# A change to a kernel

A Trainium2 kernel in Tile. Each change is traced through the code before it is run; then its result is given, and at the end why.

## The inputs

From the reference program:

~~~python
D_MODEL = 1024
BATCH = 1
SEQ = 512
DEPTH = 2
N_MIXERS = 2
HEAD_DIM = 64
ROPE_THETA = 10000.0
NORM_EPS = 1e-6
NSA_HEADS = 16
NSA_KV_HEADS = 4
CMP_LEN = 32
CMP_STRIDE = 16
CMP_HIDDEN = 256
SLC_LEN = 64
SLC_TOPK = 16
WIN_LEN = 512
FORCE_BONUS = 1e4
SLC_Q_CHUNK = 16
NSA_IN_DIM = NSA_HEADS * HEAD_DIM + 6 * NSA_KV_HEADS * HEAD_DIM + 3 * NSA_HEADS
SWA_HEADS = 16
SWA_KV_HEADS = 2
SWA_WINDOW = 128
SWA_IN_DIM = SWA_HEADS * HEAD_DIM + 2 * SWA_KV_HEADS * HEAD_DIM
Q_BLOCK = 128
D_FF = 2816
CONV_WIDTH = 3
N_A = (DEPTH + 1) // 2
N_B = DEPTH // 2
N_MIXERS_2 = 4
ROPE_THETA_2 = 500000.0
LN_EPS = 1e-5
RMS_EPS = 1e-6
MAX_POS_OFFSET = 4096
DIFF_HEADS = 8
DIFF_HEAD_DIM = 64
FOX_HEADS = 16
FOX_HEAD_DIM = 64
MLA_HEADS = 16
MLA_NOPE = 64
MLA_ROPE = 32
MLA_V = 64
MLA_Q_RANK = 384
MLA_KV_RANK = 256
MOBA_HEADS = 16
MOBA_HEAD_DIM = 64
MOBA_BLOCK = 256
MOBA_TOPK = 3
MOBA_Q_CHUNK = 32
PARTIAL_ROT = 64 // 4
DEEPNORM_ALPHA = (2 * DEPTH) ** 0.25
def setup_inputs(seed=0):
    out = dict(first_inputs(seed))
    for name, value in second_inputs(seed + 1).items():
        if name != "x":
            out[name + "_2"] = value
    return out
def setup_inputs(seed=0):
    import zlib
    import numpy as np
    out = dict(_drawn_inputs(seed))
    spreads = {}
    factors = {'nsa_cmp_pe': 5.905,
     'nsa_gate_b': 3.392,
     'swa_sinks': 2.851,
     'ffn_conv_b': 3.724,
     'norm_mix': 5.32,
     'norm_final': 2.709,
     'diff_lambda_q1_2': 200.0,
     'diff_lambda_q2_2': 8.0,
     'diff_lambda_k2_2': 8.0,
     'diff_subln_g_2': 117.378,
     'ffn_conv_b_2': 8.0,
     'swa_b_o': 8.0,
     'diff_lambda_k1_2': 8.0}
    for name, (base, spread) in spreads.items():
        noise = np.random.default_rng([zlib.crc32(name.encode()), seed]).standard_normal(out[name].shape)
        drawn = base * np.exp(spread * noise) if base else spread * noise
        out[name] = __import__('jax').numpy.asarray(drawn.astype(out[name].dtype))
    for name, factor in factors.items():
        out[name] = (out[name] * factor).astype(out[name].dtype)
    return out
~~~

## The kernel

This version passes the check below. Parts that the changes do not touch are left out, as marked.

~~~python
# ... lines 1 to 3 stand in the diff
import concourse.tile as tile
from concourse import mybir
F32 = mybir.dt.float32
F32R = mybir.dt.float32r
I32 = mybir.dt.int32
AF = mybir.ActivationFunctionType
OP = mybir.AluOpType
AX = mybir.AxisListType
PSUM = bass.MemoryType.PSUM
P = 128
T = 512
D = 1024
KD = 8
NF = 22
BIG = -1.0e30
ALPHA = math.sqrt(2.0)
# ... lines 20 to 25 stand in the diff
    want, live = [None, None], [True, True]
    while live[0] or live[1]:
        ok = [live[i] and (want[i] is None or want[i] in marks) for i in range(2)]
        assert ok[0] or ok[1], want
        if ok[0] and ok[1]:
            i = 0 if done[0] / total[0] <= done[1] / total[1] else 1
# ... lines 32 to 34 left out
        try:
            v = next(gens[i])
# ... lines 37 to 47 left out
    for _ in gen:
# ... lines 49 to 56 left out
    for _, w, u, k in sorted(events):
# ... lines 58 to 78 left out
NCOLS = _n
class Weights:
    def __init__(self, nc, pool, rb, hb):
        self.nc, self.pool, self.rb, self.hb = nc, pool, rb, hb
        self.plan = []
        self.raw, self.split = {}, {}
        self.nl = self.ns = self.nu = 0
    def add(self, ap, pool=False):
        self.plan.append((ap, pool))
    def load(self):
        ap, _ = self.plan[self.nl]
        n = ap.shape[-1]
        t = self.pool.tile([P, 1024], F32, name="wraw", tag="wraw", bufs=self.rb)
        self.nc.sync.dma_start(t[:, :n], ap)
        self.raw[self.nl] = (t, n)
        self.nl += 1
    def _split(self):
        t, n = self.raw.pop(self.ns)
        hi = self.pool.tile([P, 1024], F32R, name="whi", tag="whi", bufs=self.hb)
        lo = self.pool.tile([P, 1024], F32R, name="wlo", tag="wlo", bufs=self.hb)
        self.nc.scalar.copy(hi[:, :n], t[:, :n])
        eng = self.nc.gpsimd if self.plan[self.ns][1] else self.nc.vector
        eng.tensor_tensor(out=lo[:, :n], in0=t[:, :n], in1=hi[:, :n].bitcast(F32), op=OP.subtract)
        self.split[self.ns] = (hi, lo)
# ... lines 103 to 105 left out
    def next(self):
        while self.nl < min(self.rb, len(self.plan)) :
            self.load()
        while self.ns < min(self.nu + self.hb, len(self.plan)):
            self._split()
        r = self.split.pop(self.nu)
# ... lines 112 to 121 stand in the diff
        self.W = Weights(nc, self.wp, 3, 3)
        self.plan()
        c = self.const
        self.x = c.tile([P, KD, T], F32, name="x")
        self.cols = c.tile([P, NCOLS], F32, name="cols")
        self.ident = c.tile([P, P], F32, name="ident")
        self.tri = c.tile([P, T], F32, name="tri")
        self.ones = c.tile([P, 4], F32, name="ones")
        nc.scalar.dma_start(self.cols, I["cols"])
        self.W.load()
        for k in range(KD):
            (nc.sync if k % 2 else nc.scalar).dma_start(self.x[:, k, :], I["xT"][k])
        self.W.load()
        nc.gpsimd.dma_start(self.ident, I["ident"])
        nc.gpsimd.dma_start(self.tri, I["tri"])
# ... lines 137 to 145 stand in the diff
        o = COLS[name] + i
        return self.cols[:, o:o + n]
    def eps(self, e):
        return self.col({1e-6: "eps6", 1e-5: "eps5"}[e])
    def proj(self, ps, h, M=P):
        yield from self.proj_w(ps, h, self.W.next(), M, slice(0, T))
    def proj_w(self, ps, h, w, M, sl):
# ... lines 153 to 161 stand in the diff
        for sl in HALVES:
            for (ps, M), w in zip(todo, ws):
                _run(self.proj_w(ps, h, w, M, sl))
    def split_h(self, h, k, src, g=None):
        nc = self.nc
        hh, hl = h
        if g is None:
            nc.scalar.copy(hh[:, k], src)
            nc.vector.tensor_tensor(out=hl[:, k], in0=src, in1=hh[:, k].bitcast(F32), op=OP.subtract)
        else:
            nc.scalar.activation(hh[:, k], src, AF.Copy, scale=g)
            nc.vector.scalar_tensor_tensor(hl[:, k], src, g, hh[:, k].bitcast(F32), op0=OP.mult, op1=OP.subtract)
    def new_h(self):
        return (self.hp.tile([P, KD, T], F32R, name="hh", tag="hh", bufs=1),
                self.hp.tile([P, KD, T], F32R, name="hl", tag="hl", bufs=1))
    def acc_sq(self, acc, src, first):
        nc = self.nc
        if first:
            nc.scalar.activation(acc, src, AF.Square)
        else:
            s = self.hp.tile([P, T], F32, name="sq", tag="sq", bufs=2)
# ... lines 183 to 190 stand in the diff
        u = self.sm.tile([P, n], F32, name="u" + tag, tag="u" + tag, bufs=2)
# ... lines 192 to 195 left out
        for _ in range(3):
# ... lines 197 to 199 left out
            a = r
# ... lines 201 to 208 stand in the diff
        self.col_sum(acc, ones, tag, ps)
# ... lines 210 to 212 left out
    def rstd_rep(self, acc, eps=1e-6):
        r = self.rstd_of(acc, self.ones[:, 0:2], eps, "t", "n")
        ps = self.replicate(r, "t")
# ... lines 216 to 218 left out
    def softmax_tile(self, ps, W, mask, init, pt, nm, sm):
        nc = self.nc
        nc.vector.tensor_tensor_reduce(out=pt, in0=ps, in1=mask, scale=-0.125, scalar=init,
                                       op0=OP.add, op1=OP.min, accum_out=nm)
        nc.scalar.activation(pt, pt, AF.Exp, bias=nm, scale=-1.0, accum_out=sm)
    def causal_steps(self, qs, slot, kh, kl, st, norm, mask=None, scale=None):
        nc = self.nc
        pt = self.ap.tile([P, 1280], F32, name="pt", tag="pt", bufs=self.npt)
# ... lines 227 to 229 left out
        st["pt"] = pt
        def tiles(ts):
# ... lines 232 to 243 stand in the diff
                    src = ps[:, o:o + W]
                    o += W
                    dst = pt[:, OFF[t]:OFF[t] + W]
                    c = slice(t, t + 1)
                    if mask is None:
                        nc.vector.tensor_tensor_reduce(out=dst, in0=src, in1=self.tri[:, 384 - t * P:512], scale=-0.125,
                                                       scalar=3.0e38, op0=OP.add, op1=OP.min, accum_out=nm[:, c])
                    else:
                        mask(src, t, W, dst, nm[:, c])
                    nc.scalar.activation(dst, dst, AF.Exp, bias=nm[:, c], scale=-1.0, accum_out=sm[:, c])
                cs = slice(ts[-1], ts[0] + 1)
                nc.vector.reciprocal(rc[:, cs], sm[:, cs])
                if scale is not None:
                    nc.vector.tensor_scalar(rc[:, cs], rc[:, cs], scale, None, op0=OP.mult)
                for t in ts:
                    norm(t, pt[:, OFF[t]:OFF[t] + (t + 1) * P], rc[:, t:t + 1])
                return sum(2 * (t + 1) * 54 for t in ts)
            return f
        return [tiles([3]), tiles([2]), tiles([1, 0])]
    def transpose_steps(self, st):
        nc = self.nc
        st["T"] = {}
        def grp(js):
            def f():
# ... lines 268 to 279 stand in the diff
                nc.scalar.copy(hi[:, :w], bank[:, :w])
                nc.vector.tensor_tensor(out=lo[:, :w], in0=bank[:, :w], in1=hi[:, :w].bitcast(F32), op=OP.subtract)
                for j in js:
                    st["T"][j] = (hi, lo, st["T"][j][2])
                return n * 110
            return f
        return [grp([0]), grp([1, 3]), grp([2])]
    def pv_steps(self, st, o, vs, first, last):
        def grp(js, f0, l0):
            def f():
                c = 0
                for j in js:
                    hi, lo, off = st["T"][j]
# ... lines 293 to 301 left out
    def qstack(self, src, psum=False):
        nc = self.nc
        eng = nc.vector if psum else nc.gpsimd
        qs = self.ap.tile([P, 2, T], F32R, name="qs", tag="qs", bufs=self.nqs)
        nc.scalar.copy(qs[0:64, 0], src[0:64])
        nc.scalar.copy(qs[64:128, 1], src[64:128])
        eng.tensor_tensor(out=qs[64:128, 0], in0=src[0:64], in1=qs[0:64, 0].bitcast(F32), op=OP.subtract)
        eng.tensor_tensor(out=qs[0:64, 1], in0=src[64:128], in1=qs[64:128, 1].bitcast(F32), op=OP.subtract)
# ... lines 310 to 315 left out
            kh = self.kv.tile([P, T], F32R, name="kh", tag=self.ktag, bufs=self.nk)
            kl = self.kv.tile([P, T], F32R, name="kl", tag=self.ktag, bufs=self.nk)
# ... lines 318 to 323 left out
    def rope(self, ps, C, S, mask, bias=None):
# ... lines 325 to 339 left out
    def rope_sum(self, ps, C, S, mask, bias=None):
# ... lines 341 to 343 left out
    def plan(self):
        I, W = self.I, self.W
# ... lines 346 to 391 left out
    def prep(self, k, gain):
        xk = self.x[:, k]
        self.split_h(self.h, k, xk, self.col(gain, k))
# ... lines 395 to 398 left out
    def out_first(self, parts, need, each):
        yield ("need", need)
        for m in range(8):
            ps = self.bank("mm")
# ... lines 403 to 426 stand in the diff
    def o_split(self, o):
        nc = self.nc
        oh = self.kv.tile([P, T], F32R, name="oh", tag=self.ktag, bufs=self.nk)
        ol = self.kv.tile([P, T], F32R, name="ol", tag=self.ktag, bufs=self.nk)
        nc.scalar.copy(oh, o)
        nc.vector.tensor_tensor(out=ol, in0=o, in1=oh.bitcast(F32), op=OP.subtract)
        return oh, ol
    def o_merge(self, bank, dst):
# ... lines 435 to 438 left out
    def nsa(self):
        nc, I = self.nc, self.I
        with ExitStack() as st:
            self.kv = st.enter_context(self.tc.tile_pool(name="nsa_kv", bufs=1))
# ... lines 443 to 450 left out
            KC = kv.tile([P, 2, 4, 32], F32R, name="KC")
# ... lines 452 to 458 left out
                self.ap = ap = pre.enter_context(self.tc.tile_pool(name="nsa_hd", bufs=1))
                self.npt, self.nqs = 3, 2
                cm = ap.tile([P, 4, 2, 32], F32R, name="cm")
# ... lines 462 to 485 left out
        def each(m, ps, sl=None):
# ... lines 487 to 489 left out
    def _nsa_pre(self, ap, C, S, VT, gates, KC, VC, mask, K):
        nc, I = self.nc, self.I
# ... lines 492 to 500 left out
        for i in (0, 4, 5, 6, 7):
# ... lines 502 to 509 left out
            else:
                if i < 6:
                    m, s = self.rope(ps, C, S, mask)
                for a in range(2):
                    for par in range(2):
                        src = slice(a * 64, a * 64 + 64)
                        dst = slice(par * 64, par * 64 + 64)
                        if i < 6:
                            nc.vector.tensor_tensor(out=Ek[dst, 2 * (i - 4) + a], in0=m[src, par::2],
                                                    in1=s[src, par::2], op=OP.add)
                        else:
                            nc.vector.tensor_tensor(out=Ev[dst, 2 * (i - 6) + a], in0=ps[src, par::2],
                                                    in1=rep[src, par::2], op=OP.mult)
        banks = [self.bank("mm"), self.bank("mm"), self.bank("o"), self.bank("o")]
        hh, hl = self.h
        for c in range(4):
            wh, wl = self.W.next()
            for j in range(4):
                t = slice(j * P, (j + 1) * P)
# ... lines 529 to 537 stand in the diff
            nc.vector.scalar_tensor_tensor(VT[:, j, :, 64:128], src, r[:, j:j + 1], VT[:, j, :, 0:64].bitcast(F32),
                                           op0=OP.mult, op1=OP.subtract)
        ps = self.bank("mm")
        _run(self.proj(ps, self.h, M=48))
        z = ap.tile([P, T], F32, name="z", tag="rw", bufs=1)[:48]
        nc.vector.tensor_tensor(out=z, in0=ps[:48], in1=rep[:48], op=OP.mult)
        nc.vector.tensor_scalar(z, z, self.col("gateb")[:48], -87.0, op0=OP.add, op1=OP.max)
        nc.scalar.activation(z, z, AF.Exp, scale=-1.0)
        pst = self.bank("t")
        for t in range(4):
            nc.tensor.transpose(pst[:, t * 48:(t + 1) * 48], z[:, t * P:(t + 1) * P], self.ident[:48, :48])
# ... lines 549 to 552 left out
        for n, E in enumerate((Ek, Ev)):
            dst = psh[:124, n * 256:(n + 1) * 256]
            for half in range(2):
# ... lines 556 to 560 left out
                pb = pe.rearrange("p (l a b) -> p l a b", a=1, b=1).to_broadcast([P, 8, 4, 31])
# ... lines 562 to 564 left out
                Bh2 = Bh.rearrange("p l g c -> p l (g c)")
                Bl2 = Bl.rearrange("p l g c -> p l (g c)")
                for c in range(2):
                    wh, wl = self.W.next()
                    for i in range(4):
# ... lines 570 to 578 stand in the diff
        nc.scalar.copy(hx, psh[:124])
        nc.vector.tensor_scalar(hu, hu, 0.044715, 1.0, op0=OP.mult, op1=OP.add)
        nc.vector.tensor_tensor(out=hu, in0=hu, in1=hx, op=OP.mult)
        nc.scalar.activation(hu, hu, AF.Tanh, scale=math.sqrt(2.0 / math.pi))
# ... lines 583 to 585 left out
        for i in range(4):
            nc.tensor.transpose(pst[:, i * 124:(i + 1) * 124], hx[:, i * P:(i + 1) * P], self.ident[:124, :124])
# ... lines 588 to 591 left out
        src = pst[:, :496].rearrange("p (a b) -> p a b", b=124)
# ... lines 593 to 599 left out
        src = psk[:64, :124].rearrange("p (a b) -> p a b", b=31)
# ... lines 601 to 608 left out
        src = psv[:32, :256].rearrange("p (a b) -> p a b", b=64)
# ... lines 610 to 612 left out
    def _nsa_heads(self, ap, K, VT, gates, KC, VC, cm, idr, qs, parts):
# ... lines 614 to 616 left out
        def cmp_scores(p):
            def f():
                g = p // 2
                bank = self.bank("s")
# ... lines 621 to 630 stand in the diff
                nc.vector.tensor_reduce(out=mx, in_=pf, op=OP.max, axis=AX.X)
                nc.vector.tensor_scalar(mx, mx, -1.0e20, None, op0=OP.max)
                cf = pc.rearrange("p t h c -> p (t h) c")
                mb = mx.rearrange("p (a b) -> p a b", b=1).to_broadcast([P, 8, 32])
                nc.vector.tensor_tensor(out=cf, in0=pf, in1=mb, op=OP.subtract)
                nc.scalar.activation(cf, cf, AF.Exp, scale=0.125)
# ... lines 637 to 640 left out
                nc.vector.reciprocal(s2, s2)
                nc.vector.tensor_tensor(out=sc, in0=sc, in1=gates[:, :, 6 * p:6 * p + 6:3], op=OP.mult)
                fb = s2.rearrange("p (a b) -> p a b", b=1).to_broadcast([P, 8, 32])
                nc.gpsimd.tensor_tensor(out=cf, in0=cf, in1=fb, op=OP.mult)
                info["pc", p] = pc
                return 1200
            return f
        def cmp_transpose(p):
# ... lines 649 to 656 stand in the diff
                nc.vector.tensor_tensor(out=lo, in0=bank[:64], in1=hi.bitcast(F32), op=OP.subtract)
                info["pt", p] = (hi, lo)
                return 440
            return f
        def qk(u, go):
            i, b = u // 2, u % 2
            p, a, g = i // 2, i % 2, i // 4
            first = a == 0 and b == 0
            if not go:
                return 4 if first else 3
            st = info[u] = {}
# ... lines 668 to 671 left out
        def tpv(u, go):
            i, b = u // 2, u % 2
            p, a, g = i // 2, i % 2, i // 4
            first = a == 0 and b == 0
# ... lines 676 to 704 left out
    def ffn(self, i, rms, each):
        nc = self.nc
        with ExitStack() as st:
            fp = st.enter_context(self.tc.tile_pool(name=f"ffn{i}", bufs=1))
            gh = fp.tile([P, NF, T], F32R, name="gh")
            gl = fp.tile([P, NF, T], F32R, name="gl")
# ... lines 711 to 713 left out
            for f in range(NF):
# ... lines 715 to 717 left out
                else:
                    _run(self.proj(pa, self.h))
                    if f == 0:
                        _, rep = self.rstd_rep(self.acc)
# ... lines 722 to 732 left out
                nc.scalar.activation(th, y, AF.Tanh, scale=0.5)
# ... lines 734 to 739 left out
                    nc.vector.scalar_tensor_tensor(u, pu, 0.5, y, op0=OP.mult, op1=OP.mult)
# ... lines 741 to 752 stand in the diff
                            ws.append(self.W.next())
# ... lines 754 to 762 stand in the diff
        nc, I = self.nc, self.I
        with ExitStack() as st:
            self.kv = kv = st.enter_context(self.tc.tile_pool(name="swa_kv", bufs=1))
# ... lines 766 to 808 left out
            def first(m, ps):
# ... lines 810 to 813 left out
            def qk(i, go):
# ... lines 815 to 818 left out
                def tiles(ts):
                    def f():
                        if not box:
                            box["pt"] = ap.tile([P, 896], F32, name="pt", tag="pt", bufs=3)
                            box["nm"] = self.sm.tile([P, 4], F32, name="nm", tag="nm", bufs=6)
                            box["sm"] = self.sm.tile([P, 4], F32, name="sm", tag="sm", bufs=6)
# ... lines 825 to 830 stand in the diff
                            q = qs[p][:, a, t * P:(t + 1) * P]
                            src[t] = ps[:, (t % 2) * 256:][:, :W]
# ... lines 833 to 838 stand in the diff
                            d = box["pt"][:, WO[t]:WO[t] + W]
                            self.softmax_tile(src[t], W, wm[:, 256 - W:], nsk[:, i:i + 1], d,
                                              box["nm"][:, t:t + 1], box["sm"][:, t:t + 1])
                        sl = slice(ts[0], ts[-1] + 1)
                        e = e[:, sl]
                        nc.scalar.activation(e, box["nm"][:, sl], AF.Exp, bias=sk[:, i:i + 1])
                        nc.vector.tensor_tensor(out=e, in0=e, in1=box["sm"][:, sl], op=OP.add)
                        nc.vector.reciprocal(e, e)
                        for n, t in enumerate(ts):
                            W = 256 if t else 128
# ... lines 849 to 853 left out
            def tpv(i, go):
# ... lines 855 to 858 left out
                def trans(js):
                    def f():
# ... lines 861 to 863 left out
                        lo = ap.tile([P, T], F32R, name="ptl", tag="ptl", bufs=3)
                        for j in js:
                            box[j] = (hi, lo, n * P)
# ... lines 867 to 875 stand in the diff
                        return n * 110
                    return f
                def pv(js, first):
                    def f():
                        if first:
                            box["o"] = self.bank("o")
                        for j in js:
                            hi, lo, off = box[j]
                            w = 256 if j < 3 else 128
                            for n, part in enumerate((hi, lo)):
# ... lines 886 to 889 left out
                def end():
# ... lines 891 to 906 left out
        self.nc.vector.scalar_tensor_tensor(xm, xm, ALPHA, ps, op0=OP.mult, op1=OP.add)
    def ln_rest(self, i, whole, last=False):
        nc = self.nc
        def each(m, ps, sl=slice(0, T)):
# ... lines 911 to 932 left out
    def layer_norm(self, i, sl, x7, sq7, last):
        nc = self.nc
        ps = self.bank("t")
        ones = self.ones[:, 0:2]
# ... lines 937 to 951 left out
        for c, col in enumerate((r, mu)):
# ... lines 953 to 956 left out
        if not last:
            hh, hl = self.h
        for k in range(KD):
# ... lines 960 to 969 left out
            else:
                nc.vector.tensor_tensor(out=hl[:, k, sl], in0=xk, in1=hh[:, k, sl].bitcast(F32), op=OP.subtract)
    def values_tok(self, evac):
        hh, hl = self.h
        for half in range(2):
            banks = [self.bank("mm"), self.bank("mm"), self.bank("o"), self.bank("o")]
            for c in range(4):
                wh, wl = self.W.next()
                for j in range(4):
                    t = slice(j * P, (j + 1) * P)
# ... lines 980 to 988 stand in the diff
                evac(half, j, banks[j])
    def diff(self):
        nc, I = self.nc, self.I
        with ExitStack() as st:
            self.kv = kv = st.enter_context(self.tc.tile_pool(name="diff_kv", bufs=1))
# ... lines 994 to 999 left out
            with self.tc.tile_pool(name="diff_pre", bufs=1) as pp:
# ... lines 1001 to 1029 left out
            VH, VL = [], []
# ... lines 1031 to 1105 left out
                    of = ap.tile([P, T], F32, name="of", tag="of", bufs=1)
                    nc.vector.scalar_tensor_tensor(of, o(), g08, rr, op0=OP.mult, op1=OP.mult)
                    oh = kv.tile([P, T], F32R, name="oh", tag="vt", bufs=16)
                    ol = kv.tile([P, T], F32R, name="ol", tag="vt", bufs=16)
# ... lines 1110 to 1122 left out
    def fox(self):
        nc, I = self.nc, self.I
        with ExitStack() as st:
            self.kv = kv = st.enter_context(self.tc.tile_pool(name="fox_kv", bufs=1))
# ... lines 1127 to 1200 left out
            def tpv(i, go):
# ... lines 1202 to 1209 left out
                def end():
# ... lines 1211 to 1213 left out
                    if a == 1:
                        oh = kv.tile([P, T], F32R, name="oh", tag="vt", bufs=16)
                        ol = kv.tile([P, T], F32R, name="ol", tag="vt", bufs=16)
# ... lines 1217 to 1222 left out
                return [t[0], t[1], v[0], t[2], v[1], v[2], end]
            def heads():
                return _pipeline(16, qk, tpv, self.lag, lambda i: f"q{i // 2}" if i % 2 == 0 else None,
                                 lambda i: f"pair{i // 2}" if i % 2 else None,
                                 lambda i: f"o{i // 2}" if i % 2 else None)
            _merge(heads(), 16 * 3300.0, gen_b(), 15 * 5184.0 + KA * 8 * 648.0, 3.0 * 3300.0)
            self.new_stage()
            self.out_rest(parts, self.ln_rest(2, False), True)
    def dump(self, i):
        if self.dbg is not None:
# ... lines 1233 to 1238 stand in the diff
        for k in range(KD):
# ... lines 1240 to 1242 left out
        if upto < 2:
# ... lines 1244 to 1246 left out
        if upto < 3:
# ... lines 1248 to 1263 left out
        self.ffn(3, False, self.ln_rest(3, True, last=True))
# ... lines 1265 to 1284 left out
    idx = (lane // 32) * 16 + lane % 16
# ... lines 1286 to 1297 left out
    I = dict(_constants())
# ... lines 1299 to 1313 left out
    q, kc, vc, ks, vs, kw, vw, gt = np.split(w, np.cumsum([1024] + [256] * 6), axis=1)
    ks, kw, kc, q = heads(ks), heads(kw), heads(kc), heads(q)
# ... lines 1316 to 1360 left out
    cols = np.zeros((P, NCOLS), f)
# ... lines 1362 to 1394 left out
    I = {n: nc.dram_tensor(f"in_{n}", a.shape, mybir.dt.from_np(a.dtype), kind="ExternalInput").ap()
         for n, a in arrays.items()}
# ... lines 1397 to 1402 left out
~~~

## The check

Each version is built for the chip and then run in the instruction-level simulator with its race detector on. The run must end, and the outputs must be finite and agree with the reference within bounds. A version can fail by a data race, a semaphore race, a deadlock, NaN or inf, wrong values, a read of memory that it has not written, or a refusal by the build. The simulator fills memory that was never written with NaN and refuses most reads of bytes that still belong to an earlier tile. Tile gives a tile its slot at its first write; tiles of one tag take their slots in the order in which the code first writes them, while other ready work may be reordered; a deadlock over slots is found when the kernel is built.

## Change 1, to the kernel above

~~~diff
--- before.py
+++ after.py
@@ -1,3 +1,4 @@
+import heapq
 import math
 from contextlib import ExitStack
 import concourse.bass as bass
@@ -20,6 +21,309 @@
 OFF = [0, 128, 384, 768]
 HALVES = [slice(0, 256), slice(256, 512)]
 KA = 5
+class View:
+    def __init__(self, tile, ops, p, idx):
+        self.tile, self.ops, self.p, self.idx = tile, ops, p, idx
+    def __getitem__(self, key):
+        key = key if isinstance(key, tuple) else (key,)
+        p0, p1, _ = key[0].indices(self.p[1] - self.p[0])
+        return View(self.tile, self.ops + [("__getitem__", (key,), {})], (self.p[0] + p0, self.p[0] + p1),
+                    self.idx[tuple(key[1:])])
+    def bitcast(self, dt):
+        return View(self.tile, self.ops + [("bitcast", (dt,), {})], self.p, self.idx)
+    def to_broadcast(self, shape):
+        return View(self.tile, self.ops + [("to_broadcast", (shape,), {})], self.p, self.idx)
+    def rearrange(self, pattern, **sizes):
+        left, right = [_axes(s) for s in pattern.split("->")]
+        dims = {}
+        for names, n in zip(left[1:], self.idx.shape):
+            rest, unknown = n, None
+            for a in names:
+                if a in sizes:
+                    rest //= sizes[a]
+                else:
+                    unknown = a
+            for a in names:
+                dims[a] = sizes.get(a, rest) if a != unknown else rest
+        flat = [a for names in left[1:] for a in names]
+        order = [a for names in right[1:] for a in names]
+        x = self.idx.reshape([dims[a] for a in flat]).transpose([flat.index(a) for a in order])
+        x = x.reshape([math.prod(dims[a] for a in names) for names in right[1:]])
+        return View(self.tile, self.ops + [("rearrange", (pattern,), sizes)], self.p, x)
+    def region(self):
+        if self.tile.psum:
+            return (0, P, 0, 1 << 20)
+        return (*self.p, int(self.idx.min()), int(self.idx.max()) + 1)
+    def real(self):
+        a = self.tile.real()
+        for name, args, kw in self.ops:
+            a = getattr(a, name)(*args, **kw)
+        return a
+def _axes(s):
+    out, group = [], None
+    for tok in s.replace("(", " ( ").replace(")", " ) ").split():
+        if tok == "(":
+            group = []
+        elif tok == ")":
+            out.append(group)
+            group = None
+        elif group is None:
+            out.append([tok])
+        else:
+            group.append(tok)
+    return out
+class VTile:
+    def __init__(self, pool, shape, dtype, name, tag, bufs):
+        self.pool, self.shape, self.dtype, self.name, self.bufs = pool, shape, dtype, name, bufs
+        self.tag = pool.tags.setdefault(tag or name, Tag(bufs))
+        self.tagname = tag or name
+        self.psum = pool.space is not None
+        self.order = None
+        self.reads, self.writes, self.users = [], [], 0
+        self.handle = None
+    def real(self):
+        if self.handle is None:
+            self.handle = self.pool.handle.tile(self.shape, self.dtype, name=self.name, tag=self.tagname, bufs=self.bufs)
+        return self.handle
+class Tag:
+    def __init__(self, bufs):
+        self.n = self.next = 0
+        self.free = [0.0] * bufs
+class Pool:
+    def __init__(self, rec, name, bufs, space):
+        self.rec, self.name, self.bufs, self.space = rec, name, bufs, space
+        self.tags, self.handle, self.left, self.after = {}, None, 0, []
+    def tile(self, shape, dtype, name, tag=None, bufs=None):
+        import numpy as np
+        t = VTile(self, shape, dtype, name, tag, bufs or self.bufs)
+        return View(t, [], (0, shape[0]), np.arange(math.prod(shape[1:])).reshape(shape[1:]))
+    def __enter__(self):
+        self.after = list(self.rec.closed)
+        self.rec.pools.append(self)
+        return self
+    def __exit__(self, *a):
+        self.rec.closed.append(self)
+class Op:
+    __slots__ = ("eng", "dur", "late", "deps", "outs", "left", "calls", "key", "first", "last", "pools", "ready", "alt", "start")
+ENGINES = ("tensor", "vector", "scalar", "gpsimd", "sync")
+WRITES = ("out", "accum_out")
+class Engine:
+    def __init__(self, rec, name):
+        self.rec, self.name = rec, name
+    def __getattr__(self, method):
+        def call(*args, **kw):
+            self.rec.record(self.name, method, args, kw)
+        return call
+class Recorder:
+    def __init__(self, nc, tc):
+        self.nc, self.tc = nc, tc
+        self.pools, self.closed, self.ops, self.open_group = [], [], [], None
+        for e in ENGINES:
+            setattr(self, e, Engine(self, e))
+    def tile_pool(self, name, bufs=1, space=None):
+        return Pool(self, name, bufs, space)
+    @staticmethod
+    def _size(v):
+        return v.idx.size if isinstance(v, View) else 0
+    def cost(self, eng, method, args, kw):
+        views = [a for a in list(args) + list(kw.values()) if isinstance(a, View)]
+        out = kw.get("out", args[0] if args else None)
+        n = max([self._size(v) for k, v in list(enumerate(args)) + list(kw.items()) if isinstance(v, View) and k != "accum_out"] + [1])
+        psum = any(v.tile.psum for v in views)
+        cols = sum(1 for k, v in kw.items() if k in ("bias", "scale") and isinstance(v, View))
+        if eng == "tensor":
+            if method == "transpose":
+                return 109.0
+            w = self._size(out)
+            f32 = args[1].tile.dtype == F32 if len(args) > 1 else False
+            return max(w / 2.4 + 2.0, 54.0) * 4.0 if f32 else max(w / 2.4 + 2.0, 107.0 if w <= 128 else 54.0)
+        if eng == "vector":
+            if method == "reciprocal":
+                return (6.0 * n + 66.0) / 0.96
+            if method in ("tensor_scalar", "tensor_copy", "memset") and not psum:
+                return (n / 2.0 + 66.0) / 0.96
+            return (n + 66.0) / 0.96
+        if eng == "scalar":
+            return (n + (64.0 if psum else 112.0)) / 1.2 + 93.0 * cols + (93.0 if "accum_out" in kw else 0.0)
+        if eng == "gpsimd":
+            if method == "tensor_scalar":
+                return 330.0 + n / 1.2
+            if method == "tensor_tensor":
+                return 150.0 + 2.1 * n
+            return 100.0 + 3.4 * n
+        return 60.0
+    def group(self):
+        return _Group(self)
+    def record(self, eng, method, args, kw):
+        if method == "dma_start":
+            dma = True
+        else:
+            dma = False
+        out = kw.get("out", args[0] if args else None)
+        writes = [v for v in (out, kw.get("accum_out")) if isinstance(v, View)]
+        reads = [v for v in list(args) + list(kw.values()) if isinstance(v, View) and all(v is not w for w in writes)]
+        if self.open_group is not None and self.open_group.op is not None:
+            op = self.open_group.op
+            assert op.eng == eng
+        else:
+            op = Op()
+            op.eng, op.dur, op.late, op.deps, op.outs, op.calls = eng, 0.0, 0.0, {}, [], []
+            op.key = len(self.ops)
+            op.first, op.last, op.pools, op.alt, op.ready = [], [], set(), None, 0.0
+            self.ops.append(op)
+            if self.open_group is not None:
+                self.open_group.op = op
+        op.calls.append((eng, method, args, kw))
+        if dma:
+            op.dur += 60.0 if eng == "sync" else 100.0
+            op.late = 2200.0
+            for v in (args[0], args[1]):
+                if isinstance(v, View):
+                    op.late += self._size(v) * 4 * P / 330.0
+                    break
+        else:
+            op.dur += self.cost(eng, method, args, kw)
+        for v in reads:
+            t, r = v.tile, v.region()
+            for o, w in t.writes:
+                if o is not op and _hits(r, w):
+                    op.deps[o.key] = True
+            t.reads.append((op, r))
+        for v in writes:
+            t, r = v.tile, v.region()
+            for o, w in t.writes:
+                if o is not op and _hits(r, w):
+                    op.deps.setdefault(o.key, False)
+            for o, w in t.reads:
+                if o is not op and _hits(r, w):
+                    op.deps.setdefault(o.key, False)
+            t.reads = [(o, w) for o, w in t.reads if o is op or not _covers(r, w)]
+            t.writes = [(o, w) for o, w in t.writes if not _covers(r, w)] + [(op, r)]
+        for v in reads + writes:
+            t = v.tile
+            op.pools.add(t.pool)
+            if t.order is None:
+                t.order = t.tag.n
+                t.tag.n += 1
+                op.first.append(t)
+            if not op.last or t not in op.last:
+                op.last.append(t)
+            t.users += 0 if getattr(t, "lastop", None) is op else 1
+            t.lastop = op
+    def schedule(self, slack=120.0):
+        ops = self.ops
+        for op in ops:
+            for k in op.deps:
+                ops[k].outs.append(op)
+            op.left = len(op.deps)
+            for p in op.pools:
+                p.left += 1
+        left = {id(t): t.users for op in ops for t in op.first}
+        cand = {e: [] for e in ENGINES}
+        free = {e: 0.0 for e in ENGINES}
+        for op in ops:
+            if not op.left:
+                cand[op.eng].append(op)
+        inf = float("inf")
+        def when(op):
+            s = max(free[op.eng], op.ready)
+            for t in op.first:
+                g = t.tag
+                if g.next != t.order or not g.free:
+                    return inf
+                if g.free[0] > s:
+                    s = g.free[0]
+            for p in op.pools:
+                for q in p.after:
+                    if q.left:
+                        return inf
+            return s
+        def pick(e):
+            best, start = None, inf
+            lo = inf
+            seen = []
+            for op in cand[e]:
+                s = when(op)
+                if s < inf:
+                    seen.append((s, op))
+                    lo = min(lo, s)
+            for s, op in seen:
+                if s <= lo + slack and (best is None or op.key < best.key):
+                    best, start = op, s
+            return start, best
+        order, todo = [], len(ops)
+        now = {e: pick(e) for e in ENGINES}
+        dma_free = 0.0
+        while todo:
+            e = min(ENGINES, key=lambda x: now[x][0])
+            start, op = now[e]
+            assert op is not None, "stuck"
+            cand[e].remove(op)
+            end = start + op.dur
+            free[e] = end
+            op.start = start
+            order.append(op)
+            todo -= 1
+            done = end
+            if op.late:
+                done = max(end, dma_free) + op.late
+                dma_free = done - 2200.0
+            for t in op.first:
+                heapq.heappop(t.tag.free)
+                t.tag.next += 1
+            for t in op.last:
+                left[id(t)] -= 1
+                if not left[id(t)]:
+                    heapq.heappush(t.tag.free, done + 130.0)
+            for p in op.pools:
+                p.left -= 1
+            for o in op.outs:
+                raw = o.deps[op.key]
+                if o.eng == e and not op.late:
+                    r = end + (0.0 if e == "tensor" or not raw else 127.0)
+                else:
+                    r = done + (200.0 if "tensor" in (e, o.eng) else 130.0)
+                o.ready = max(o.ready, r)
+                o.left -= 1
+                if not o.left:
+                    cand[o.eng].append(o)
+            now = {x: pick(x) for x in ENGINES}
+        return order
+    def emit(self, order):
+        stack, opened = [], 0
+        for op in order:
+            last = max(self.pools.index(p) for p in op.pools)
+            while opened <= last:
+                p = self.pools[opened]
+                opened += 1
+                while stack and stack[-1][0] in p.after:
+                    stack.pop()[1].__exit__(None, None, None)
+                cm = self.tc.tile_pool(name=p.name, bufs=p.bufs, **({"space": p.space} if p.space else {}))
+                p.handle = cm.__enter__()
+                stack.append((p, cm))
+            for eng, method, args, kw in op.calls:
+                args = [a.real() if isinstance(a, View) else a for a in args]
+                kw = {k: a.real() if isinstance(a, View) else a for k, a in kw.items()}
+                getattr(getattr(self.nc, eng), method)(*args, **kw)
+            args = kw = None
+            for t in op.last:
+                t.users -= 1
+                if not t.users:
+                    t.handle = None
+        while stack:
+            stack.pop()[1].__exit__(None, None, None)
+class _Group:
+    def __init__(self, rec):
+        self.rec, self.op = rec, None
+    def __enter__(self):
+        assert self.rec.open_group is None
+        self.rec.open_group = self
+    def __exit__(self, *a):
+        self.rec.open_group = None
+def _hits(a, b):
+    return a[0] < b[1] and b[0] < a[1] and a[2] < b[3] and b[2] < a[3]
+def _covers(a, b):
+    return a[0] <= b[0] and b[1] <= a[1] and a[2] <= b[2] and b[3] <= a[3]
 def _merge(gen_a, ta, gen_b, tb, lead=0.0):
     marks = set()
     gens, total, done = [gen_a, gen_b], [ta, tb], [lead, 0.0]
@@ -112,10 +416,12 @@
         self.nu += 1
         return r
 class Kernel:
-    lag = 0.6
+    lag = 1.0
+    nbanks = dict(mm=2, s=2, t=2, o=2)
     def __init__(self, ctx, tc, I, out, dbg=None):
-        self.ctx, self.tc, self.nc, self.I, self.out, self.dbg = ctx, tc, tc.nc, I, out, dbg
-        nc = self.nc
+        self.ctx, self.I, self.out, self.dbg = ctx, I, out, dbg
+        self.nc = nc = Recorder(tc.nc, tc)
+        tc = self.tc = nc
         self.const = ctx.enter_context(tc.tile_pool(name="const", bufs=1))
         self.ps = ctx.enter_context(tc.tile_pool(name="ps", bufs=2, space=PSUM))
         self.wp = ctx.enter_context(tc.tile_pool(name="wp", bufs=1))
@@ -137,9 +443,14 @@
         nc.vector.memset(self.ones[:, 0:2], 1.0 / D)
         nc.vector.memset(self.ones[:, 2:4], 1.0 / P)
     def bank(self, tag):
-        return self.ps.tile([P, T], F32, name="b" + tag, tag=tag, bufs=2)
+        return self.ps.tile([P, T], F32, name="b" + tag, tag=tag, bufs=self.nbanks[tag])
     def mm(self, out, l, r, start, stop):
         self.nc.tensor.matmul(out, l, r, start=start, stop=stop)
+    def mm3(self, out, w, a, start, stop):
+        with self.nc.group():
+            self.mm(out, w[0], a[0], start, False)
+            self.mm(out, w[1], a[0], False, False)
+            self.mm(out, w[0], a[1], False, stop)
     def table(self, name):
         self.nc.scalar.preload_act_table_set(name)
     def col(self, name, i=0, n=1):
@@ -153,9 +464,7 @@
         wh, wl = [a[:, :KD * M].rearrange("p (k m) -> p k m", k=KD) for a in w]
         hh, hl = h
         for k in range(KD):
-            self.mm(ps[:M, sl], wh[:, k], hh[:, k, sl], k == 0, False)
-            self.mm(ps[:M, sl], wl[:, k], hh[:, k, sl], False, False)
-            self.mm(ps[:M, sl], wh[:, k], hl[:, k, sl], False, k == KD - 1)
+            self.mm3(ps[:M, sl], (wh[:, k], wl[:, k]), (hh[:, k, sl], hl[:, k, sl]), k == 0, k == KD - 1)
             yield 648
     def proj_halves(self, todo, h):
         ws = [self.W.next() for _ in todo]
@@ -183,8 +492,9 @@
             nc.scalar.activation(s, src, AF.Square)
             nc.vector.tensor_tensor(out=acc, in0=acc, in1=s, op=OP.add)
     def col_sum(self, src, ones, name, ps):
-        for i in range(4):
-            self.mm(ps[:, 2 * i:2 * i + 2], src[:, i * P:(i + 1) * P], ones, True, True)
+        with self.nc.group():
+            for i in range(4):
+                self.mm(ps[:, 2 * i:2 * i + 2], src[:, i * P:(i + 1) * P], ones, True, True)
     def rsqrt(self, v, n, tag):
         nc = self.nc
         y = self.sm.tile([P, n], I32, name="y" + tag, tag="y" + tag, bufs=2)
@@ -201,8 +511,9 @@
         return r
     def replicate(self, col, tag, out=None):
         ps = self.bank(tag)
-        for i in range(4):
-            self.mm(ps[:, i * P:(i + 1) * P], col[:, i:i + 1].to_broadcast([P, P]), self.ident, True, True)
+        with self.nc.group():
+            for i in range(4):
+                self.mm(ps[:, i * P:(i + 1) * P], col[:, i:i + 1].to_broadcast([P, P]), self.ident, True, True)
         return ps
     def rstd_of(self, acc, ones, eps, bank, tag):
         ps = self.bank(bank)
@@ -232,12 +543,13 @@
             def f():
                 ps = self.bank("s")
                 o = 0
-                for t in ts:
-                    W = (t + 1) * P
-                    q = qs()[:, slot, t * P:(t + 1) * P]
-                    self.mm(ps[:, o:o + W], q, kh()[:, :W], True, False)
-                    self.mm(ps[:, o:o + W], q, kl()[:, :W], False, True)
-                    o += W
+                with nc.group():
+                    for t in ts:
+                        W = (t + 1) * P
+                        q = qs()[:, slot, t * P:(t + 1) * P]
+                        self.mm(ps[:, o:o + W], q, kh()[:, :W], True, False)
+                        self.mm(ps[:, o:o + W], q, kl()[:, :W], False, True)
+                        o += W
                 o = 0
                 for t in ts:
                     W = (t + 1) * P
@@ -268,12 +580,13 @@
                 bank = self.bank("t")
                 pt = st["pt"]
                 n = 0
-                for j in js:
-                    st["T"][j] = (None, None, n * P)
-                    for t in range(j, 4):
-                        nc.tensor.transpose(bank[:, n * P:(n + 1) * P],
-                                            pt[:, OFF[t] + j * P:OFF[t] + (j + 1) * P], self.ident)
-                        n += 1
+                with nc.group():
+                    for j in js:
+                        st["T"][j] = (None, None, n * P)
+                        for t in range(j, 4):
+                            nc.tensor.transpose(bank[:, n * P:(n + 1) * P],
+                                                pt[:, OFF[t] + j * P:OFF[t] + (j + 1) * P], self.ident)
+                            n += 1
                 hi = self.ap.tile([P, T], F32R, name="pth", tag="pth", bufs=3)
                 lo = self.ap.tile([P, T], F32R, name="ptl", tag="ptl", bufs=3)
                 w = n * P
@@ -403,24 +716,19 @@
             wh, wl = [a[:, :KA * P].rearrange("p (k m) -> p k m", k=KA) for a in self.W.next()]
             for k in range(KA):
                 oh, ol = parts[k]
-                self.mm(ps, wh[:, k], oh, k == 0, False)
-                self.mm(ps, wl[:, k], oh, False, False)
-                self.mm(ps, wh[:, k], ol, False, k == KA - 1)
+                self.mm3(ps, (wh[:, k], wl[:, k]), (oh, ol), k == 0, k == KA - 1)
                 yield 648
             each(m, ps)
     def out_rest(self, parts, each, halves=False):
         n = KD - KA
         for c in range(4):
             wh, wl = [a[:, :2 * n * P].rearrange("p (m k c) -> p m k c", m=2, k=n) for a in self.W.next()]
-            banks = [self.bank("mm"), self.bank("mm")]
             for sl in (HALVES if halves and c == 3 else [slice(0, T)]):
                 for i in range(2):
-                    ps = banks[i]
+                    ps = self.bank("mm" if sl.start == 0 else "o")
                     for k in range(n):
                         oh, ol = parts[KA + k]
-                        self.mm(ps[:, sl], wh[:, i, k], oh[:, sl], k == 0, False)
-                        self.mm(ps[:, sl], wl[:, i, k], oh[:, sl], False, False)
-                        self.mm(ps[:, sl], wh[:, i, k], ol[:, sl], False, k == n - 1)
+                        self.mm3(ps[:, sl], (wh[:, i, k], wl[:, i, k]), (oh[:, sl], ol[:, sl]), k == 0, k == n - 1)
                     each(2 * c + i, ps, sl)
     def add_first(self, m, ps):
         self.nc.vector.tensor_tensor(out=self.x[:, m], in0=ps, in1=self.x[:, m], op=OP.add)
@@ -529,9 +837,7 @@
                 for kk in range(2):
                     k = 2 * c + kk
                     a, b = wh[:, kk * T:(kk + 1) * T], wl[:, kk * T:(kk + 1) * T]
-                    self.mm(banks[j], hh[:, k, t], a, k == 0, False)
-                    self.mm(banks[j], hh[:, k, t], b, False, False)
-                    self.mm(banks[j], hl[:, k, t], a, False, k == 7)
+                    self.mm3(banks[j], (hh[:, k, t], hl[:, k, t]), (a, b), k == 0, k == 7)
         for j in range(4):
             src = banks[j].rearrange("p (s d) -> p s d", d=64)
             nc.scalar.activation(VT[:, j, :, 0:64], src, AF.Copy, scale=r[:, j:j + 1])
@@ -570,9 +876,7 @@
                         l = 4 * c + i
                         a, b = wh[:, i * 256:(i + 1) * 256], wl[:, i * 256:(i + 1) * 256]
                         first, last = half == 0 and l == 0, half == 1 and l == 7
-                        self.mm(dst, Bh2[:, l], a, first, False)
-                        self.mm(dst, Bh2[:, l], b, False, False)
-                        self.mm(dst, Bl2[:, l], a, False, last)
+                        self.mm3(dst, (Bh2[:, l], Bl2[:, l]), (a, b), first, last)
         hx = ap.tile([P, T], F32, name="hx", tag="rm", bufs=2)[:124]
         hu = ap.tile([P, T], F32, name="hu", tag="rs", bufs=1)[:124]
         nc.scalar.activation(hu, psh[:124], AF.Square)
@@ -621,10 +925,11 @@
                 ps = bank[:, :256].rearrange("p (t h c) -> p t h c", t=4, h=2)
                 self.mm(bank[:, :256], idr, cm.rearrange("p t h c -> p (t h c)"), True, False)
                 for t in range(4):
-                    for h in range(2):
-                        q = qs[p][:, h, t * P:(t + 1) * P]
-                        self.mm(ps[:, t, h], q, KC[:, 0, g], False, False)
-                        self.mm(ps[:, t, h], q, KC[:, 1, g], False, t == 3 and h == 1)
+                    with nc.group():
+                        for h in range(2):
+                            q = qs[p][:, h, t * P:(t + 1) * P]
+                            self.mm(ps[:, t, h], q, KC[:, 0, g], False, False)
+                            self.mm(ps[:, t, h], q, KC[:, 1, g], False, t == 3 and h == 1)
                 pc = ap.tile([P, 4, 2, 32], F32, name="pc", tag="pc", bufs=2)
                 mx = self.sm.tile([P, 8], F32, name="mx", tag="mx", bufs=2)
                 pf = ps.rearrange("p t h c -> p (t h) c")
@@ -649,8 +954,9 @@
             def f():
                 pc = info.pop(("pc", p))
                 bank = self.bank("t")
-                for t in range(4):
-                    nc.tensor.transpose(bank[:64, t * P:(t + 1) * P], pc[:, t].rearrange("p h c -> p (h c)"), self.ident)
+                with nc.group():
+                    for t in range(4):
+                        nc.tensor.transpose(bank[:64, t * P:(t + 1) * P], pc[:, t].rearrange("p h c -> p (h c)"), self.ident)
                 hi = ap.tile([P, T], F32R, name="pch", tag="pth", bufs=3)[:64]
                 lo = ap.tile([P, T], F32R, name="pcl", tag="ptl", bufs=3)[:64]
                 nc.scalar.copy(hi, bank[:64])
@@ -741,12 +1047,12 @@
                 nc.scalar.copy(gh[:, f], u)
                 nc.vector.tensor_tensor(out=gl[:, f], in0=u, in1=gh[:, f].bitcast(F32), op=OP.subtract)
             for m in range(8):
-                ps = self.bank("mm")
                 if m == 0:
                     self.new_stage()
                 ws = []
                 halves = m == 7 and not rms
                 for sl in (HALVES if halves else [slice(0, T)]):
+                    ps = self.bank("mm" if sl.start == 0 else "o")
                     f = 0
                     for i, n in enumerate((8, 7, 7)):
                         if len(ws) < 3:
@@ -754,9 +1060,7 @@
                         wh, wl = ws[i]
                         for c in range(n):
                             a, b = wh[:, c * P:(c + 1) * P], wl[:, c * P:(c + 1) * P]
-                            self.mm(ps[:, sl], a, gh[:, f, sl], f == 0, False)
-                            self.mm(ps[:, sl], b, gh[:, f, sl], False, False)
-                            self.mm(ps[:, sl], a, gl[:, f, sl], False, f == NF - 1)
+                            self.mm3(ps[:, sl], (a, b), (gh[:, f, sl], gl[:, f, sl]), f == 0, f == NF - 1)
                             f += 1
                     each(m, ps, sl)
     def swa(self):
@@ -825,6 +1129,8 @@
                         c = 0
                         ps = self.bank("s")
                         src = {}
+                        grp = nc.group()
+                        grp.__enter__()
                         for t in ts:
                             lo = max(t - 1, 0) * P
                             W = (t + 1) * P - lo
@@ -833,6 +1139,7 @@
                             self.mm(src[t], q, K[g][0][:, lo:lo + W], True, False)
                             self.mm(src[t], q, K[g][1][:, lo:lo + W], False, True)
                             c += 2 * W / 2.4
+                        grp.__exit__()
                         e = self.sm.tile([P, 4], F32, name="es", tag="es", bufs=4)
                         for t in ts:
                             W = 256 if t else 128
@@ -867,9 +1174,10 @@
                             blocks = [box["pt"][:, WO[j] + (128 if j else 0):][:, :P]]
                             if j < 3:
                                 blocks.append(box["pt"][:, WO[j + 1]:WO[j + 1] + P])
-                            for b in blocks:
-                                nc.tensor.transpose(bank[:, n * P:(n + 1) * P], b, self.ident)
-                                n += 1
+                            with nc.group():
+                                for b in blocks:
+                                    nc.tensor.transpose(bank[:, n * P:(n + 1) * P], b, self.ident)
+                                    n += 1
                         w = n * P
                         nc.scalar.copy(hi[:, :w], bank[:, :w])
                         nc.vector.tensor_tensor(out=lo[:, :w], in0=bank[:, :w], in1=hi[:, :w].bitcast(F32), op=OP.subtract)
@@ -980,9 +1288,7 @@
                     for kk in range(2):
                         k = 2 * c + kk
                         a, b = wh[:, kk * T:(kk + 1) * T], wl[:, kk * T:(kk + 1) * T]
-                        self.mm(banks[j], hh[:, k, t], a, k == 0, False)
-                        self.mm(banks[j], hh[:, k, t], b, False, False)
-                        self.mm(banks[j], hl[:, k, t], a, False, k == 7)
+                        self.mm3(banks[j], (hh[:, k, t], hl[:, k, t]), (a, b), k == 0, k == 7)
                 if half == 0 and c == 0:
                     yield
             for j in range(4):
@@ -1233,6 +1539,11 @@
             for k in range(KD):
                 self.nc.sync.dma_start(self.dbg[i, k], self.x[:, k])
     def build(self, upto=9):
+        self.stages(upto)
+        order = self.nc.schedule()
+        with self.nc.tc.manual_schedule():
+            self.nc.emit(order)
+    def stages(self, upto):
         self.hp = self.ctx.enter_context(self.tc.tile_pool(name="hp", bufs=1))
         self.sm = self.ctx.enter_context(self.tc.tile_pool(name="sm", bufs=1))
         self.new_stage()
~~~

### Trace

1. The hunks in order:
- Import of `heapq`.
- New classes `View`, `VTile`, `Tag`, `Pool`, `Op`, `Engine`, `Recorder`, `_Group`, plus `_hits` and `_covers`: calls are recorded, ordered, then emitted.
- `Kernel.__init__`: `lag` 0.6 to 1.0, `nbanks` of two each, `self.nc` and `self.tc` become the recorder.
- `bank`, `mm3`: bank counts from the table; three matmuls form one group.
- `proj_w`, `col_sum`, `replicate`, `causal_steps`, `transpose_steps`: grouped TensorE calls.
- `out_first`, `out_rest`: `mm3`; the second half moves to tag `o`.
- `_nsa_pre`, `cmp_scores`, `cmp_transpose`: grouped.
- `ffn`: bank taken inside the half loop, tag `o` for the second half.
- `swa`, `values_tok`: grouped.
- `build`: `stages`, `schedule`, `emit` under `manual_schedule`.

2. Does `View` track the bytes a real operand touches? `self.x[:, k, :]` with k=3 gives `idx[(3, slice)]`, elements 1536..2047, region (0,128,1536,2048). `ps[:, (t % 2) * 256:][:, :W]` with t=1, W=256 gives 256..511. `z = ap.tile(...)[:48]` gives partitions 0..47. For `rearrange("p (k m) -> p k m", k=8)` on 1024 elements, `rest` is 1024//8=128, so m=128 and the index array is [8,128]. For `"p (a b) -> p a b"`, b=1, a becomes 8 for `s2`. A broadcast keeps the indices of its source. These are right, or wider than the truth.

3. Strided writes are boxed. `m[src, par::2]` at par=1 covers 1..511, though only odd elements are touched. Could `_covers` erase a record still needed? The covering write first runs `op.deps.setdefault(o.key, False)` on every hit, so a later reader that depends only on the newer write follows the older one transitively. The same holds for dropped reads.

4. In-place calls: `nc.scalar.activation(dst, dst, AF.Exp, ...)` passes one object twice, and `all(v is not w for w in writes)` drops it from `reads`. Is the RAW edge lost? `dst` is still in `writes`, and the write loop adds an edge to the previous writer and to earlier readers. At most the flag is False instead of True, which changes the estimated time by at most 127 ns. The order survives, and the real Tile context sees the real call and makes the semaphore.

5. PSUM: `region()` returns the whole bank, so its writers form one chain. For `proj_w`, trip k=0 has start=True on the first matmul only; k=4 has none; k=7 sets stop on the third. Each group depends on the previous one. The Trainium skill's PSUM page says that a starting matmul clears the bits over the whole bank and its quadrants. Can an unrelated start fall inside a chain? Another tile cannot hold the bank, and starts in the same tile are recorded in order. `cmp_scores` has its single start over columns 0..255, then groups t=0..3, all chained. `psh` finishes n=0 before n=1 starts. In `values_tok`, four banks interleave, each with its own chain: 4 banks, tags `mm` 2 and `o` 2.

6. Operand order in `mm3`: the old sums are w0·a0, w1·a0, w0·a1. In `values_tok`, (hh,hl) and (a,b) now give hh·a, hl·a, hh·b. The old order was hh·a, hh·b, hl·a. The same three products are summed. `proj_w` and `ffn` keep their order exactly.

7. Could `schedule` get stuck? Take the lowest-numbered unscheduled op. Its dependencies have lower keys and are done. Its tile has `g.next == t.order`, because every earlier tile of the tag was first touched by a lower op. Any slot held belongs to an earlier tile that would also be held in recorded order, so recorded feasibility is enough. One op with two first-touched tiles of one tag would block itself. The groups write a single bank each, `kh`/`kl` and `hi`/`lo` are written by separate ops, and `out`/`accum_out` pairs use different tags (`pt` and `nm`). It does not occur.

8. Does `lag = 1.0` break recorded feasibility? `_pipeline`'s body is mostly left out. If `qk(i)` spans i..i+1 and `tpv(i)` starts at i+2, then `tpv(0)` runs beside `qk(2)`, `tpv(7)` beside `qk(9)`, and `tpv(15)` alone: three `pt` tiles. NSA has `self.npt` 3 and SWA `bufs=3`; `nm`, `sm` in SWA have 6. The diff and fox values are unseen.

9. Emission: could Tile see a slot wanted before its release? `heappush` comes only when the last user is ordered, and `emit` follows `order`, with `t.handle = None` after the last user. Edges all run backwards in this one order, so the instructions form no cycle. Pools: `when` returns infinity while any `q.left` in `p.after` is nonzero, and the stack pops those pools before opening p. Nested pools close last-in first-out, so `nsa_hd` leaves before `nsa_kv`.

10. `out_rest` with halves, c=3: slice 0 writes columns 0..255 of two `mm` banks, slice 1 writes columns 256..511 of two `o` banks. Does `each` read the unwritten half? It receives `sl`, as before; earlier, at slice 0, the right half was also not yet written for this result. The body of `ln_rest`'s `each` is left out. In `ffn`, m=7, slice 1, the new `o` bank gets f=0 with start=True, and `ws` holds three weight pairs from slice 0, as `W.hb`=3 allows. PSUM totals 4×2=8 banks, exactly the memory.

11. DMA: `dma_start(t[:, :n], ap)` counts args[0] as a write and `I[...]` is no `View`. A store has an AP as args[0], and its source counts as a read. DRAM carries no edge in the recorder; the printed uses are constant inputs and outputs, and no line shows a write read back.

12. `preload_act_table_set(name)` has no `View`, so `op.pools` would be empty and `max(...)` in `emit` would raise. Is it called? `table` is defined, but no printed line calls it; the callers, if any, are in left-out lines, so this stays open. `manual_schedule` is likewise an unseen method of the real context; nothing printed shows it missing.

13. Weighing: no printed line gives a fault. The riskiest new access is the reuse of PSUM and SBUF slots under the reordered emission, closed by `g.next != t.order`, the push after the last user and the backward edges. The residual risks are an unseen table preload, left-out buffer counts under the longer lag, and unprinted calls that the recorder does not support. The forecast is that the version passes.

Verdict before the run: it passes the check (chance of passing: 73 in 100).

### Result

The version deadlocked.

~~~text
DeadlockException: Deadlock detected!
Tile wraw_1317 (needed by I-1318, InstDMACopy from kernel.py::307) is waiting for a slot of tag 'wraw' (without tag= or offset=, a tile's tag is its name) of pool 'wp' (bufs=3); all of that tag's slots are held by wraw_1020, wraw_839, wraw_920.
Tile pt_1140 (needed by I-1142, InstCustomDveAnt from kernel.py::307) is waiting for a slot of tag 'pt' (without tag= or offset=, a tile's tag is its name) of pool 'nsa_hd' (bufs=3); all of that tag's slots are held by pt_1031, pt_1066, pt_991.
Tile bs_1155 (needed by I-1156, InstMatmult from kernel.py::307) is waiting for a slot of tag 's' of pool 'ps' (bufs=2); all of that tag's slots are held by bs_1090, bs_1121.
If the tiles on a line above must be live at the same time, raise bufs= for their tag or give some of them another tag.
  line 1709, in kernel: with tile.TileContext(nc) as tc, ExitStack() as ctx:
~~~

## Trying a fix

The build finds `wraw_1317`, `pt_1140` and `bs_1155` waiting, with every slot of their tags held; three `pt` tiles fill `nsa_hd`. `record` puts a tile into `op.first` only for the op recorded first, and only that op meets the slot test in `when`. `causal_steps` writes one `pt` in disjoint column ranges: t=3, then 2, then 1 and 0. `_hits` gives no edge between them. When the recorded opener gets `inf` for want of a slot, a t=2 write can still be picked. `emit` then calls `real()`, and the write asks Tile for a slot that `g.free` never granted. Vector blocks there, so the `s` banks that it reads likely stay held, and the raw weights behind them. A repair must order every user behind the opener; an edge in `record` does so for all tags.

~~~diff
--- before.py
+++ after.py
@@ -207,4 +207,7 @@
                 t.tag.n += 1
                 op.first.append(t)
+                t.opener = op
+            elif t.opener is not op:
+                op.deps.setdefault(t.opener.key, False)
             if not op.last or t not in op.last:
                 op.last.append(t)
~~~

Each tile is now opened in emission by the op that passed the slot test, so live tiles of a tag never exceed its buffers, and users run after it. The new edges point to lower keys and form no cycle; `setdefault` keeps existing RAW flags. The risk is that the stricter order meets `assert op is not None, "stuck"` if the recorded order with `lag = 1.0` needs more slots than left-out lines grant, or that a hidden numerical or space fault appears. Passing is more likely. Chance of passing: 80 in 100.

The patched version passed the check.

The run confirms that ordering every later user behind `t.opener` cures this deadlock; the patched version was not run on a chip. It adds more order than needed: a disjoint write may no longer overtake the opener even with a slot free. So "must order every user behind the opener" is too strong: by reading, testing and taking the slot at whichever op is ordered first, in `when` and at the `heappop`, would also do. The new edge acts on every tag, so the run does not single out `pt` as the tag whose tile was overtaken; that comes from the printed writes and the message.

## Why change 1 failed

The rule given with the check decides the case: Tile gives a tile its slot at its first write, whichever op that is. The recorder has to count the slot at that same op. Before the change no recorder stood between the code and Tile: `causal_steps` issued its t=3 write first, so code order and slot order agreed, and no second account of slots existed.

On a chip. The build stops while the instructions are being ordered, so no program exists and nothing reaches a chip.

The trace in hindsight. Step 7 holds for what it asked: `schedule` did not stick, and the message comes from Tile. It did not ask whether Tile could place its tiles in the order that `schedule` returns. Step 9 asked that and went wrong in taking backward edges and the late `heappush` as enough. It did not look at the `heappop`, which an overtaking op never performs. Step 13 named slot reuse as the riskiest access and closed it with `g.next != t.order`, a test that overtaking ops skip.

Step 2's regions are exact for contiguous slices. Applied to `pt`, t=3 writes 768..1279 and t=2 writes 384..767, so neither depends on the other. Following those two ops through `when` with an empty `g.free` would have shown one barred and the other allowed. Step 5's whole-bank region orders PSUM writers, but disjoint writes to an SBUF tile had no such chain until the patched version tied the tile's users to the opener. Step 8's count of at most three live `pt` tiles assumed recorded order, so it could not settle this.

To carry over. When a change adds its own instruction scheduler over Tile, check that a slot is tested and taken at whichever op is ordered first on a tile, or that no other op on it can be ordered before the one that takes it. Use a tile with disjoint, mutually unordered writes and a full tag as the test case.
